# A change to a kernel

A Trainium2 kernel in raw Bass. Each change is traced through the code before it is run; then its result is given, and at the end why.

## The inputs

From the reference program:

~~~python
D_MODEL = 1024
BATCH = 1
SEQ = 256
DEPTH = 2
NUM_MIXERS = 4
RMS_EPS = 1e-6
ROPE_THETA = 500000.0
ATTN_BLOCK = 128
SSM_D_INNER = 2 * D_MODEL
SSM_HEAD_DIM = 64
SSM_N_HEADS = SSM_D_INNER // SSM_HEAD_DIM
SSM_D_STATE = 128
SSM_N_GROUPS = 8
SSM_CONV = 4
SSM_CHUNK = 128
SSM_BC_DIM = SSM_N_GROUPS * SSM_D_STATE
SSM_CONV_DIM = SSM_D_INNER + 2 * SSM_BC_DIM
SSM_IN_COLS = SSM_D_INNER + SSM_CONV_DIM + SSM_N_HEADS
SSM_DT_MIN = 0.001
SSM_DT_MAX = 0.1
MLA_N_HEADS = 16
MLA_Q_LORA = 3 * D_MODEL // 8
MLA_KV_LORA = D_MODEL // 4
MLA_NOPE_DIM = 128
MLA_ROPE_DIM = 64
MLA_V_DIM = 128
MLA_QK_DIM = MLA_NOPE_DIM + MLA_ROPE_DIM
MLA_WIDTH = MLA_N_HEADS * MLA_V_DIM
MLA_IN_COLS = MLA_Q_LORA + MLA_KV_LORA + MLA_ROPE_DIM + MLA_WIDTH
FOX_N_HEADS = 16
FOX_HEAD_DIM = 128
FOX_WIDTH = FOX_N_HEADS * FOX_HEAD_DIM
FOX_IN_COLS = 3 * FOX_WIDTH + FOX_N_HEADS + FOX_WIDTH
FOX_F_BIAS_MEAN = 3.0
DIL_CONFIGS = ((128, 1), (512, 4), (2048, 16))
DIL_N_HEADS = 8
DEPTH_2 = 1
def setup_inputs(seed=0):
    out = dict(first_inputs(seed))
    for name, value in second_inputs(seed + 1).items():
        if name != "x":
            out[name + "_2"] = value
    return out
def setup_inputs(seed=0):
    import zlib
    import numpy as np
    out = dict(_drawn_inputs(seed))
    spreads = {}
    factors = {'ssm_D': 5.974,
     'ssm_norm_w': 3.597,
     'mla_q_norm_w': 8.0,
     'mla_kv_norm_w': 8.0,
     'cmp_pos_k_2': 64.0,
     'cmp_pos_v_2': 23.49,
     'conv_b_2': 3.808,
     'conv_ln_g_2': 2.893,
     'conv_ln_b_2': 8.0,
     'b_conv_out_2': 4.987,
     'ffn_conv_b_2': 4.095,
     'g_ple_2': 21.632}
    for name, (base, spread) in spreads.items():
        noise = np.random.default_rng([zlib.crc32(name.encode()), seed]).standard_normal(out[name].shape)
        drawn = base * np.exp(spread * noise) if base else spread * noise
        out[name] = __import__('jax').numpy.asarray(drawn.astype(out[name].dtype))
    for name, factor in factors.items():
        out[name] = (out[name] * factor).astype(out[name].dtype)
    return out
~~~

## The kernel

This version passes the check below. Parts that the changes do not touch are left out, as marked.

~~~python
from contextlib import ExitStack
import numpy as np
import concourse.bass as bass
from concourse import mybir
P = 128
T = 256
TB = T // P
DM = 1024
KD = DM // P
EPS = 1e-6
SSM_DI, SSM_H, SSM_G, SSM_N = 2048, 32, 8, 128
SSM_PAIRS = SSM_DI // P
SSM_CT = (SSM_DI + 2 * SSM_G * SSM_N) // P
SSM_TAPS = 4
MLA_H, MLA_Q, MLA_KV, MLA_R, MLA_D = 16, 384, 256, 64, 128
NSA_G, NSA_J, NSA_D = 2, 4, 64
CMP_LEN, CMP_STRIDE, CMP_HID = 32, 16, 256
N_CMP = (T - CMP_LEN) // CMP_STRIDE + 1
CPAD = 32
NSA_UNITS = 16
GATES_BEFORE = [8, 9, 10, 11, 0, 1, 2, 3]
GATES_BETWEEN = {0: 4, 1: 5, 2: 6, 3: 7, 4: 12, 7: 13, 10: 14, 13: 15}
CONV_BETWEEN = {5: 0, 6: 1, 8: 2, 9: 3, 11: 4, 12: 5, 14: 6, 15: 7}
CONV_CT, CONV_TAPS = 4, 31
FF = 2816
KF = FF // P
FF_TAPS = 3
NEG = -1e30
MIX_TAPS = 5
NEWTON = 3
BLK = 8
SLAB = BLK * P
DT_COLS = 32
RAW_RING, PART_RING = 6, 6
PROJ_BANKS = 3
OWN_BANK = {("xbc2", 0): 6, ("xbc3", 0): 3, ("v1", 1): 6, ("v3", 1): 6, ("cv1", 0): 5}
LOAD_TILES, STORE_TILES = 2, 2
FINAL_DVE = 6
FIRST_SLABS = 2
FIRST_COLS = 8
WARM_UP = 20
PIECE = 512
STATIONARY_AT = 64
def weight_jobs():
    r = np.arange
    jobs = []
    def add(name, array, cols, consumer, kind="F", rows=None):
        jobs.append((name, array, np.asarray(cols), rows, kind, consumer))
    pad = lambda cols: np.concatenate([cols, np.full(P - len(cols), -1)])
    zero = SSM_DI
    add("dt", "ssm_in_w", pad(r(SSM_H) + 2 * SSM_DI + 2 * SSM_G * SSM_N), "dve")
    for c in range(SSM_CT):
        ch = conv_tile(c)
        add(f"xbc{c}", "ssm_in_w", zero + ch * P + r(P), "dve")
    for j in range(SSM_PAIRS):
        add(f"sz{j}", "ssm_in_w", j * P + r(P), "dve")
    for n in range(KD):
        add(f"so{n}", "ssm_out_w", n * P + r(P), "dve")
    for n in range(2):
        add(f"ckv{n}", "mla_in_w", MLA_Q + n * P + r(P), "dve")
    for n in range(3):
        add(f"cq{n}", "mla_in_w", n * P + r(P), "dve")
    kr = MLA_Q + MLA_KV + r(MLA_R)
    add("kr", "mla_in_w", np.concatenate([kr, kr]), "dve")
    zc = MLA_Q + MLA_KV + MLA_R
    def z_gate(h):
        add(f"mz{h}", "mla_in_w", zc + h * P + r(P), "dve")
    z_gate(0)
    z_gate(1)
    for n in range(4):
        cols = np.concatenate([(4 * n + i) * 2 * P + P + r(P) for i in range(4)])
        add(f"v{n}", "mla_ukv_w", cols, "act", "V")
    for i in range(MLA_H // 2):
        cols = np.concatenate([(2 * i + e) * 192 + P + r(MLA_R) for e in range(2)])
        add(f"qr{i}", "mla_uq_w", cols, "dve")
    def head(h):
        add(f"kn{h}", "mla_ukv_w", h * 2 * P + r(P), "act")
        add(f"qn{h}", "mla_uq_w", h * 192 + r(P), "act")
    head(0)
    head(1)
    for h in range(MLA_H):
        if h + 2 < MLA_H:
            head(h + 2)
            z_gate(h + 2)
    for n in range(KD):
        add(f"mo{n}", "mla_out_w", n * P + r(P), "dve")
    conv0 = 512 + 768 + 24
    merge0 = conv0 + 1024
    def merge_gate(n):
        add(f"mg{n}", "w_in_2", merge0 + n * P + r(P), "dve")
    for i in range(CONV_CT):
        add(f"cg{i}", "w_in_2", conv0 + 512 + i * P + r(P), "dve")
        add(f"cv{i}", "w_in_2", conv0 + i * P + r(P), "dve")
    for c in range(2):
        add(f"kvc{c}", "w_in_2", 512 + c * P + r(P), "dve")
    for j in range(NSA_J):
        cols = np.concatenate([g * 256 + j * 64 + r(64) for g in range(2)])
        add(f"nq{j}", "w_in_2", cols, "dve")
    add("ks", "w_in_2", 512 + 2 * P + r(P), "dve")
    add("kw", "w_in_2", 512 + 4 * P + r(P), "dve")
    add("vsw", "w_in_2", np.concatenate([512 + 3 * P + r(P), 512 + 5 * P + r(P)]), "act", "V")
    add("gates", "w_in_2", pad(512 + 768 + r(24)), "dve")
    merge_gate(GATES_BEFORE[0])
    add("hk", "w_cmp_k1_2", r(CMP_HID), "act", "C")
    for n in GATES_BEFORE[1:3]:
        merge_gate(n)
    add("hv", "w_cmp_v1_2", r(CMP_HID), "act", "C")
    for n in GATES_BEFORE[3:5]:
        merge_gate(n)
    for s in "kv":
        add(f"c{s}", f"w_cmp_{s}2_2", np.concatenate([r(64), r(64)]), "act")
    for n in GATES_BEFORE[5:]:
        merge_gate(n)
    for x in range(NSA_UNITS):
        if x in CONV_BETWEEN:
            add(f"yb{CONV_BETWEEN[x]}", "w_conv_out_2", CONV_BETWEEN[x] * P + r(P), "dve")
        if x in GATES_BETWEEN:
# ... lines 118 to 123 left out
    for i in range(KF):
        add(f"fg{i}", "w_up_2", i * P + r(P), "dve")
        add(f"fv{i}", "w_up_2", FF + i * P + r(P), "dve")
# ... lines 127 to 133 left out
    return jobs
def conv_tile(c):
    return c + SSM_PAIRS if c < 16 else c - 16
K_OF = {"ssm_in_w": 8, "ssm_out_w": 16, "mla_in_w": 8, "mla_uq_w": 3, "mla_ukv_w": 2, "mla_out_w": 16,
        "w_in_2": 8, "w_cmp_k1_2": 16, "w_cmp_v1_2": 16, "w_cmp_k2_2": 2, "w_cmp_v2_2": 2, "w_conv_out_2": 4,
        "w_o_nsa_2": 4, "w_out_2": 8, "w_up_2": 8, "w_down_2": KF, "w_ple_gate_2": 8, "w_ple_2": 2}
class Job:
    def __init__(self, name, kind, kt, wide, out, consumer, used):
        self.name, self.kind, self.kt, self.wide, self.out = name, kind, kt, wide, out
        self.consumer, self.used = consumer, used
        self.n_out = TB if kind == "V" else 1
        self.blocks = kt * wide
        self.at = [None] * kt
# ... lines 147 to 151 left out
SPLIT = {f"{name}0": [(f"{name}{n}", k0, k1) for k0, k1 in ((0, SO_EARLY), (SO_EARLY, 16)) for n in range(SO_FIRST)]
         for name in ("so", "mo")}
def plan():
    jobs, block, out = {}, 0, 0
# ... lines 156 to 158 left out
    for name, array, cols, _, kind, consumer in weight_jobs():
        kt, wide = K_OF[array], len(cols) // P
        j = jobs[name] = Job(name, kind, kt, wide, out, consumer, used[consumer])
# ... lines 162 to 167 left out
        elif not any(name == n for split in SPLIT.values() for n, _, _ in split):
            parts.append((name, 0, kt))
    last_use = {}
    for name, k0, k1 in parts:
        j = jobs[name]
        block += -block % j.wide
        for k in range(k0, k1):
# ... lines 175 to 178 left out
    for s, (name, k) in sorted(last_use.items()):
        j = jobs[name]
        if k == j.kt - 1:
# ... lines 182 to 185 left out
    return jobs, freed, done_with, releases, -(-block // BLK)
def output_banks(jobs):
    ring, bank, left_by = 0, [], []
    for j in jobs.values():
# ... lines 190 to 206 left out
CONST_COLS = {"ident": 0, "swap": 128, "mask_s": 256, "mask_t": 384, "cmp_add": 768, "cmp_ok": 896,
              "cos": 1024, "sin": 1280}
N_CONST = 1536
def build(nc, slabs_dram, vec_dram, const_dram, x_dram, p_dram, out_dram):
    f32, f32r, bf16, i32 = mybir.dt.float32, mybir.dt.float32r, mybir.dt.bfloat16, mybir.dt.int32
    ALU, ACT, AX = mybir.AluOpType, mybir.ActivationFunctionType, mybir.AxisListType
    jobs, freed, done_with, releases, n_slabs = plan()
    bank, left_by = output_banks(jobs)
    VC, n_vec = vector_columns()
    ctx = ExitStack()
    with ctx:
# ... lines 218 to 236 left out
        ident_b = sb("ident_b", [P, P], bf16)
        mask_s = sb("mask_s", [P, P], bf16)
        cmp_add = sb("cmp_add", [P, P], bf16)
        start_at(0)
        ones = sb("ones", [P, P])
        sqsum = sb("sqsum", [P, 2, T])
        late = sb("late", [P, T])
        ident = cst[:, 0:128]
# ... lines 245 to 265 left out
        uh, ul = ar("uh", [KD, T], f32r), ar("ul", [KD, T], f32r)
# ... lines 267 to 333 left out
        psum = [ctx.enter_context(nc.psum_tensor(f"ps{i}", [P, 512], f32)) for i in range(8)]
        PS_TR, PS_S, PS_Y, PS_M = psum[3], [psum[4], psum[5]], psum[6], psum[7]
# ... lines 336 to 350 left out
        def merge_gated(n):
            return PS_S[n % 2][:, T:2 * T]
        def merge_sum(n):
            return PS_S[n % 2][:, 0:T]
# ... lines 355 to 368 left out
        class Norm:
            count = squares = adds = scaled = parts = 0
            def __init__(self, src, kt, width, gain, ready, hi=None, lo=None, out=None, sqb=None, summed=False,
                         late=False, squared=True, groups=1, pool_low=False):
                self.src, self.kt, self.width, self.gain, self.ready = src, kt, width, gain, ready
                self.hi, self.lo, self.out, self.summed, self.late = hi, lo, out, summed, late
# ... lines 375 to 382 left out
                Norm.squares += kt if squared else 0
                Norm.adds += kt - 1 if summed and squared else 0
                Norm.scaled += 1 if late else kt
                Norm.parts += kt if hi else 0
        tile_of = lambda t: (lambda k: t[:, k, :])
        def evac(name):
            return lambda k: (f"{freed[jobs[f'{name}{k}'].out][0]}_evac", freed[jobs[f"{name}{k}"].out][1])
        sum_acc = PS_M
        into_u = dict(hi=tile_of(uh), lo=tile_of(ul), summed=True, late=True)
# ... lines 392 to 401 left out
        n_kv = Norm(tile_of(ckr), 2, MLA_KV, "kvnorm", evac("ckv"), tile_of(ckh), tile_of(ckl),
                    sqb=lambda k: sq[:, 4 + k, :])
        n_q = Norm(tile_of(cqr), 3, MLA_Q, "qnorm", evac("cq"), tile_of(cqh), tile_of(cql))
        n_fin1 = Norm(tile_of(h), 8, DM, "final1", evac("mo"), out=tile_of(h), summed=True, squared=False)
        n_mix = Norm(tile_of(h), 8, DM, None, evac("mo"), sqb=lambda k: sq[:, 2 * (k % 4):2 * (k % 4) + 2, :], **into_u)
        n_mix.sum, n_mix.col, n_mix.root, n_fin1.root = sqsum[:, 1, :], TB, late_tok, root1
        n_fin1.t0, n_fin1.a0, n_mix.left, n_mix.read = n_mix.t0, n_mix.a0, n_fin1.left, n_fin1.read
        n_mix.d0, n_fin1.d0 = n_fin1.d0, n_fin1.d0 + 1
        n_mix.spread, n_fin1.spread = n_fin1.i, n_mix.i
        n_fin1.rstd = PS_TR[:, T:2 * T]
        n_ln = Norm(tile_of(ccv), CONV_CT, CONV_CT * P, "ln_g", lambda k: ("ln_centred", 1), out=lambda k: sq[:, k, :],
                    sqb=lambda k: sq[:, 4 + k, :])
        n_ffn = Norm(tile_of(h), 8, DM, "g_ffn", evac("wo"), **into_u)
        n_ple = Norm(tile_of(h), 8, DM, "g_ple", evac("fd"), **into_u)
        n_fin2 = Norm(tile_of(h), 8, DM, "g_final", lambda k: ("ple_added", k + 1), out=tile_of(outb), summed=True)
        def gain(n, k):
            if n is n_mix:
                return gain12[:, k:k + 1]
            name, at = n.gain if isinstance(n.gain, tuple) else (n.gain, 0)
            return v(name, at + k)
        def slab_cols(s):
            return BLK * DT_COLS if s == 0 else SLAB
        block = ctx.enter_context(nc.Block())
        @block.sync
        def _(sp_):
            for s in range(n_slabs):
                if s == 0:
                    sp_.dma_start(h[:, 0:LOAD_TILES, :], x_dram[:, 0:LOAD_TILES, :]).then_inc(sem("x_in0"), 16)
                    sp_.dma_start(vec[:, 0:FIRST_COLS], vec_dram[:, 0:FIRST_COLS]).then_inc(sem("gain_in"), 16)
                elif s == 1:
                    for i in range(LOAD_TILES, KD, LOAD_TILES):
                        sp_.dma_start(h[:, i:i + LOAD_TILES, :], x_dram[:, i:i + LOAD_TILES, :])\
                            .then_inc(sem(f"x_in{i // LOAD_TILES}"), 16)
                elif s == 4:
                    sp_.dma_start(cst[:], const_dram).then_inc(sem("const_in"), 16)
                    sp_.dma_start(vec[:, FIRST_COLS:], vec_dram[:, FIRST_COLS:]).then_inc(sem("vec_in"), 16)
                wait(sp_, "wl_ready", s - RAW_RING + 1)
                n = slab_cols(s)
                sp_.dma_start(raw[:, s % RAW_RING, 0:n], slabs_dram[s][:, 0:n]).then_inc(sem(f"slab_in{s % RAW_RING}"), 16)
                if s == jobs["fg8"].slab0:
                    wait(sp_, "dve_evac", freed[jobs["wo7"].out][1])
                    sp_.dma_start(pin[:], p_dram).then_inc(sem("p_in"), 16)
            for k in (0, 2, FINAL_DVE, 4):
                if k < FINAL_DVE:
                    sp_.wait_ge(sem("norm_scaled"), n_fin2.d0 + k + STORE_TILES)
                else:
                    sp_.wait_ge(sem("final_rest"), KD - FINAL_DVE)
                sp_.dma_start(out_dram[:, k:k + STORE_TILES, :], outb[:, k:k + STORE_TILES, :])\
                    .then_inc(sem("stored"), 16)
            sp_.wait_ge(sem("stored"), 16 * (KD // STORE_TILES))
        @block.gpsimd
        def _(pool):
            pool.wait_ge(sem("wl_ready"), FIRST_SLABS)
            for s in range(FIRST_SLABS, n_slabs):
                pool.wait_ge(sem("wh_ready"), s + 1)
                nc.gpsimd.tensor_tensor(wl[:, s % PART_RING, :], raw[:, s % RAW_RING, :],
                                        wh[:, s % PART_RING, :].bitcast(f32), ALU.subtract).then_inc(sem("wl_ready"), 1)
                for g, n in enumerate(n_grp[:-1]):
                    if s == jobs["sz0"].slab0 + 2 * g + 8:
                        pool.wait_ge(sem("norm_sq"), n.t0 + 2)
                        nc.gpsimd.tensor_tensor(n.sqb(0), n.sqb(0), n.sqb(1), ALU.add).then_inc(sem("sq_paired"), 1)
                for g, n in enumerate(n_grp):
                    if s == jobs["sz0"].slab0 + min(2 * g + 10, 2 * SSM_G + 5):
                        for k in range(n.kt):
                            pool.wait_ge(sem("norm_hi"), n.p0 + k + 1)
                            nc.gpsimd.tensor_tensor(n.lo(k), n.sqb(k), n.hi(k).bitcast(f32), ALU.subtract)\
                                .then_inc(sem("norm_lo"), 1)
            pool.wait_ge(sem("final_copy"), 1)
            for k in range(FINAL_DVE, KD):
                pool.wait_ge(sem("final_gain"), k - FINAL_DVE + 1)
                nc.gpsimd.tensor_tensor(outb[:, k, :], outb[:, k, :], late[:], ALU.mult).then_inc(sem("final_rest"), 1)
# ... lines 473 to 481 stand in the diff
                        who, n = freed[left_by[o]]
                        wait(pe, f"{who}_evac", n)
# ... lines 484 to 489 stand in the diff
                    b = j.at[k]
                    s = b // BLK
                    if s == 1 and b % BLK < BLK // 2:
                        pe.wait_ge(sem("wl_half"), 1)
                    elif s >= seen[0]:
                        pe.wait_ge(sem("wl_ready"), s + 1)
                        seen[0] = s + 1
                    c = (b % BLK) * width
                    w_h = wh[:, s % PART_RING, c:c + n_cols]
                    w_l = wl[:, s % PART_RING, c:c + n_cols]
                    for t, o in enumerate(outs):
                        first, last = k == 0, k == j.kt - 1
                        if j.kind == "F":
                            a_h, a_l = hi(k), lo(k)
                            res = o[0:width, 0:a_h.shape[-1]]
                            nc.tensor.matmul(res, w_h, a_h, start=first, stop=False)
                            nc.tensor.matmul(res, w_l, a_h, start=False, stop=False)
                            ins = nc.tensor.matmul(res, w_h, a_l, start=False, stop=last)
                        else:
                            rows = slice(t * P, (t + 1) * P)
                            a_h, a_l = hi(k)[:, rows], lo(k)[:, rows]
                            res = o[:, 0:n_cols]
                            nc.tensor.matmul(res, a_h, w_h, start=first, stop=False)
                            nc.tensor.matmul(res, a_h, w_l, start=False, stop=False)
                            ins = nc.tensor.matmul(res, a_l, w_h, start=False, stop=last)
                        if last:
                            ins.then_inc(sem("proj_done"), 1)
                    if (name, k) in releases:
                        ins.then_inc(sem("slab_done"), 1)
            def norm_sum(n):
                wait(pe, "norm_scaled", n.left)
                if n.summed:
                    pe.wait_ge(sem("sq_added"), n.a0 + n.kt - 1)
                per = n.kt // n.groups
                for c in range(n.groups * TB):
                    g, b = divmod(c, TB)
                    for k in range(1) if n.summed else range(g * per, (g + 1) * per):
                        if b == 0 and not n.summed:
                            wait(pe, "norm_sq", n.t0 + k + 1)
                        src = n.sum if n.summed else n.sqb(k)
                        ins = nc.tensor.matmul(PS_M[:, n.col + c:n.col + c + 1], src[:, b * P:(b + 1) * P], ones[:, 0:1],
                                               start=n.summed or k == g * per, stop=n.summed or k == (g + 1) * per - 1)
                ins.then_inc(sem("norm_sum"), 1)
            def group_sum(g):
                n = n_grp[g]
                wait(pe, "norm_scaled", n.left)
                pe.wait_ge(sem("sq_paired"), g + 1)
                for b in range(TB):
                    ins = nc.tensor.matmul(PS_M[:, n.col + b:n.col + b + 1], n.sqb(0)[:, b * P:(b + 1) * P], ones[:, 0:1],
                                           start=True, stop=True)
                ins.then_inc(sem("norm_sum"), 1)
            def norm_spread(n):
                pe.wait_ge(sem("norm_root"), n.i + 1)
                for b in range(n.groups * TB):
                    ins = nc.tensor.transpose(n.rstd[:, b * P:(b + 1) * P], n.root[:, b:b + 1].broadcast_to([P, P]), ident)
                ins.then_inc(sem("norm_spread"), 1)
            def norm(n):
                norm_sum(n)
                norm_spread(n)
            def parts_ready(n):
                return lambda k: wait(pe, "norm_lo", n.p0 + k + 1)
            def parts_then_sum(*norms):
                def ready(k):
                    wait(pe, "norm_lo", norms[-1].p0 + k + 1)
                    if k == KD - 1:
                        for n in norms:
                            norm_sum(n)
                return ready
            u = lambda k: uh[:, k, :]
            u_lo = lambda k: ul[:, k, :]
            pe.wait_ge(sem("memset"), 2)
            for _ in range(WARM_UP):
                nc.tensor.matmul(PS_TR[:, 0:P], ones[:], ones[:], start=True, stop=True)
            project("dt", u, u_lo, parts_ready(n_ssm))
            for c in range(SSM_CT):
                project(f"xbc{c}", u, u_lo)
                if c == 0:
                    norm_sum(n_ssm)
                elif c == 1:
                    pe.wait_ge(sem("const_in"), 16)
                    norm_spread(n_ssm)
                if c == 19:
                    pe.wait_ge(sem("dt_scan"), 8)
                    pe.wait_ge(sem("masks"), 1)
                    for i, src in enumerate((dtT, acr)):
                        for b in range(TB):
                            o = PS_TR[:, (2 * i + b) * SSM_H:(2 * i + b + 1) * SSM_H]
                            ins = nc.tensor.transpose(o, src[0:SSM_H, b * P:(b + 1) * P], ident[0:SSM_H, 0:SSM_H])
                    ins.then_inc(sem("dt_tr"), 1)
            def x_transpose(j):
# ... lines 580 to 583 left out
                for b in range(TB):
                    ins = nc.tensor.transpose(PS_TR[:, b * P:(b + 1) * P], xs[:, j, b * P:(b + 1) * P], ident)
                ins.then_inc(sem("x_tr"), 1)
            def decay_pair(hd):
                for e in range(2):
# ... lines 589 to 591 left out
                    for c in (0, 2):
                        nc.tensor.matmul(PS_S[e][:, c * P:(c + 1) * P], mask_s[:], ident_b[:], start=c == 0, stop=False,
                                         skip_group_check=True)
                for e in range(2):
                    r_ = slice(64 * e, 64 * e + 64)
                    nc.tensor.matmul(PS_S[e][:, 0:3 * P], sel[r_, hd + e:hd + e + 1].broadcast_to([64, P]), acp[r_, :],
# ... lines 598 to 618 left out
            project("sz0", u, u_lo)
            decay_pair(0)
            for j in range(SSM_PAIRS - 1):
                project(f"sz{j + 1}", u, u_lo)
# ... lines 623 to 633 left out
            def so_part(n, k0, k1, between=()):
                def ready(k):
# ... lines 636 to 639 left out
                project_part(f"so{n}", tile_of(ynh), tile_of(ynl), k0, k1, ready)
# ... lines 641 to 648 left out
            for n in range(SO_FIRST, KD):
                project(f"so{n}", tile_of(ynh), tile_of(ynl))
            for i, n in enumerate(["ckv0", "ckv1", "cq0", "cq1", "cq2", "kr"]):
                project(n, u, u_lo, parts_then_sum(n_mla) if i == 0 else None)
                if n == "ckv1":
                    norm_spread(n_mla)
                elif n == "cq1":
                    norm_sum(n_kv)
            norm_spread(n_kv)
            project("mz0", u, u_lo)
            norm_sum(n_q)
            project("mz1", u, u_lo)
            def rope_swap(i):
                if i:
                    pe.wait_ge(sem("rope_copied"), i)
                else:
                    pe.wait_ge(sem("dve_evac"), freed[jobs["kr"].out][1])
# ... lines 666 to 670 left out
            for n in range(4):
                if n == 1:
                    wait(pe, "gated", SSM_PAIRS)
                project(f"v{n}", tile_of(ckh), tile_of(ckl), parts_ready(n_kv) if n == 0 else None)
                if n == 0:
                    norm_spread(n_q)
            for i in range(8):
                project(f"qr{i}", tile_of(cqh), tile_of(cql), parts_ready(n_q) if i == 0 else None)
                if i:
                    rope_swap(i)
            def scores(p):
                wait(pe, "act_evac", freed[jobs[f"qn{2 * p + 1}"].out][1])
# ... lines 683 to 687 left out
                for b in range(TB):
                    for e in range(2):
                        r_ = slice(64 * e, 64 * e + 64)
                        nc.tensor.matmul(PS_S[e][:, cols[b]], qr[r_, p, b * P:(b + 1) * P], kr[r_, 0:(b + 1) * P],
                                         start=b == 0, stop=False, skip_group_check=True)
                for e in range(2):
                    for b in range(TB):
                        nc.tensor.matmul(PS_S[e][:, cols[b]], qn[:, e, b * P:(b + 1) * P], kn[:, e, 0:(b + 1) * P],
                                         start=False, stop=False, skip_group_check=True)
                    for d in (0, 2):
                        ins = nc.tensor.matmul(PS_S[e][:, d * P:(d + 1) * P], ident_b[:], mask_s[:], start=False,
                                               stop=True, skip_group_check=True)
                    ins.then_inc(sem("score"), 1)
            def prob_transpose(hd):
# ... lines 702 to 705 left out
                for c in range(3):
                    ins = nc.tensor.transpose(PS_TR[:, c * P:(c + 1) * P], pn[:, hd % 2, c * P:(c + 1) * P], ident)
                ins.then_inc(sem("prob_tr"), 1)
            def values(hd):
# ... lines 710 to 713 left out
                elif hd == 1:
                    wait(pe, "norm_scaled", n_q.d0 + n_q.kt)
# ... lines 716 to 719 left out
            def head_proj(hd):
                project(f"kn{hd}", tile_of(ckh), tile_of(ckl))
                project(f"qn{hd}", tile_of(cqh), tile_of(cql))
# ... lines 723 to 726 left out
            for p in range(MLA_H // 2 - 1):
                for hd in (2 * p, 2 * p + 1):
                    head_proj(hd + 2)
                    project(f"mz{hd + 2}", u, u_lo)
# ... lines 731 to 734 left out
            def mo_part(n, k0, k1, between=()):
                def ready(k):
# ... lines 737 to 740 left out
                project_part(f"mo{n}", tile_of(ogh), tile_of(ogl), k0, k1, ready)
# ... lines 742 to 747 left out
            for n in range(SO_FIRST, KD):
                project(f"mo{n}", tile_of(ogh), tile_of(ogl))
            for i in range(CONV_CT):
                project(f"cg{i}", u, u_lo, parts_then_sum(n_fin1, n_mix) if i == 0 else None)
# ... lines 752 to 755 left out
                project(f"cv{i}", u, u_lo)
# ... lines 757 to 759 left out
            for n in ["kvc0", "kvc1", "nq0", "nq1", "nq2", "nq3", "ks", "kw", "vsw", "gates",
                      f"mg{GATES_BEFORE[0]}"]:
                project(n, u, u_lo)
            wait(pe, "norm_scaled", n_fin1.d0 + KD)
            wait(pe, "gates_sig", 1)
            for b in range(TB):
                ins = nc.tensor.transpose(PS_TR[:, b * P:(b + 1) * P], gT[:, b * P:(b + 1) * P], ident)
            ins.then_inc(sem("gates_tr"), 1)
            project("hk", tile_of(cxh), tile_of(cxl), lambda k: pe.wait_ge(sem("cmp_lo"), 1))
            for n in GATES_BEFORE[1:3]:
                project(f"mg{n}", u, u_lo)
            project("hv", tile_of(cxh), tile_of(cxl))
            project(f"mg{GATES_BEFORE[3]}", u, u_lo)
            pe.wait_ge(sem("act_evac"), freed[jobs["hv"].out][1])
            pe.wait_ge(sem("gates_read"), 1)
            for n in range(2):
                ins = nc.tensor.transpose(PS_TR[:, n * P:(n + 1) * P], hg[:, n * P:(n + 1) * P], ident)
            ins.then_inc(sem("cmp_hid_tr"), 1)
            project(f"mg{GATES_BEFORE[4]}", u, u_lo)
            for i, s in enumerate("kv"):
                project(f"c{s}", (lambda k, i=i: hgh[:, k, 64 * i:64 * i + 64]), (lambda k, i=i: hgl[:, k, 64 * i:64 * i + 64]),
                        lambda k: pe.wait_ge(sem("cmp_hid_lo"), 1))
            project(f"mg{GATES_BEFORE[5]}", u, u_lo)
            pe.wait_ge(sem("act_evac"), freed[jobs["cv"].out][1])
            nc.tensor.transpose(PS_TR[:, 0:P], vcT[:, :], ident).then_inc(sem("vc_tr"), 1)
            def conv_mean():
                pe.wait_ge(sem("conv_tap"), CONV_CT * (CONV_TAPS + 1))
                for k in range(CONV_CT):
                    ins = nc.tensor.matmul(conv_avg, ones[:], ccv[:, k, :], start=k == 0, stop=k == CONV_CT - 1)
                ins.then_inc(sem("ln_sum"), 1)
            def cmp_scores(j):
# ... lines 791 to 795 left out
                nc.tensor.matmul(cmp_logits, ident_b[:], cmp_add[:], start=False, stop=True,
                                 skip_group_check=True).then_inc(sem("cmp_score"), 1)
            def pair_scores(p):
                j, ty = divmod(p, 2)
                if p == 0:
                    for n in ("nq3", "ks", "kw"):
                        wait(pe, "dve_evac", freed[jobs[n].out][1])
# ... lines 803 to 806 left out
                for b in range(TB):
                    cols = slice(0, P) if b == 0 else slice(P, 3 * P)
                    for g in range(NSA_G):
                        r_ = slice(64 * g, 64 * g + 64)
                        nc.tensor.matmul(PS_S[g][:, cols], nq[r_, j, b * P:(b + 1) * P], key[r_, 0:(b + 1) * P],
                                         start=b == 0, stop=False, skip_group_check=True)
                for g in range(NSA_G):
                    for d in (0, 2):
                        ins = nc.tensor.matmul(PS_S[g][:, d * P:(d + 1) * P], ident_b[:], mask_n[:], start=False,
                                               stop=True, skip_group_check=True)
                    ins.then_inc(sem("nscore"), 1)
            def unit_transpose(x):
                wait(pe, "nprob_norm", x + 1)
                wait(pe, "nprob_tr_read", x)
                if x == 0:
                    wait(pe, "vc_read", 1)
                for c in range(3):
                    ins = nc.tensor.transpose(PS_TR[:, c * P:(c + 1) * P], npn[:, x % 4, c * P:(c + 1) * P], ident)
                ins.then_inc(sem("nprob_tr"), 1)
            def pair_accumulate(p):
                j, ty = divmod(p, 2)
                wait(pe, "nprob_tr_read", 2 * p + 2)
                if ty == 0:
                    wait(pe, "natt_lo", j)
                    pe.wait_ge(sem("ln_centred"), 1)
                for b in range(TB):
                    for g in range(NSA_G):
                        vcol = slice(ty * P + 64 * g, ty * P + 64 * g + 64)
                        ins = nc.tensor.matmul(PS_Y[64 * g:64 * g + 64, b * P:T], vsw[:, b, vcol],
                                               npT[:, g, b * T:T + b * P], start=ty == 0 and b == 0, stop=False,
                                               skip_group_check=True)
                ins.then_inc(sem("nvalue"), 1)
            def cmp_transpose(j):
                wait(pe, "cmp_prob", j + 1)
                nc.tensor.transpose(cmp_turned, cpn[:, :], ident).then_inc(sem("cmp_tr"), 1)
            def cmp_values(j):
                wait(pe, "cmp_tr_read", j + 1)
                for b in range(TB):
                    ins = nc.tensor.matmul(PS_Y[:, b * P:(b + 1) * P], vc[:, b, :], cpT[:], start=False, stop=b == 1,
                                           skip_group_check=True)
                ins.then_inc(sem("natt"), 1)
            cmp_scores(0)
            pair_scores(0)
            project(f"mg{GATES_BEFORE[6]}", u, u_lo)
            project(f"mg{GATES_BEFORE[7]}", u, u_lo)
            cmp_transpose(0)
            conv_mean()
            pair_scores(1)
            def sum_at_four(k):
                if k == 4:
                    pe.wait_ge(sem("cmp_tr_read"), 1)
                    norm_sum(n_ln)
            for x in range(NSA_UNITS):
                j, p = x // 4, x // 2
                unit_transpose(x)
                if x in CONV_BETWEEN:
                    project(f"yb{CONV_BETWEEN[x]}", tile_of(cnh), tile_of(cnl),
                            (lambda k: wait(pe, "conv_lo", k + 1)) if CONV_BETWEEN[x] == 0 else None)
                if x in GATES_BETWEEN:
                    project(f"mg{GATES_BETWEEN[x]}", u, u_lo, sum_at_four if x == 0 else None)
                if x == 1:
                    norm_spread(n_ln)
                elif x % 4 == 2 and j:
                    cmp_transpose(j)
                if x % 2:
                    pair_accumulate(p)
                    if p + 2 < NSA_UNITS // 2:
                        pair_scores(p + 2)
                if x % 4 == 3:
                    cmp_values(j)
                if x % 4 == 3 and j + 1 < NSA_J:
                    if j == 0:
                        pe.wait_ge(sem("conv_silu"), CONV_CT)
                    cmp_scores(j + 1)
            for n in range(KD):
# ... lines 882 to 890 stand in the diff
                project(f"fd{n}", tile_of(ffh), tile_of(ffl), (lambda k: wait(pe, "ff_lo", k + 1)) if n == 0 else None)
            for n in range(KD + 1):
                if n < KD:
                    project(f"pg{n}", u, u_lo, parts_then_sum(n_ple) if n == 0 else None)
                if n == 1:
                    norm_spread(n_ple)
                if n:
                    project(f"pw{n - 1}", tile_of(ph), tile_of(pl), (lambda k: wait(pe, "p_lo", 1)) if n == 1 else None)
            pe.wait_ge(sem("sq_added"), n_fin2.a0 + KD - 2)
            wait(pe, "norm_sq", n_fin2.t0 + KD)
            for b in range(TB):
                c = slice(b * P, (b + 1) * P)
                nc.tensor.matmul(PS_M[:, b:b + 1], n_fin2.sum[:, c], ones[:, 0:1], start=True, stop=False)
                ins = nc.tensor.matmul(PS_M[:, b:b + 1], n_fin2.sqb(KD - 1)[:, c], ones[:, 0:1], start=False, stop=True)
            ins.then_inc(sem("norm_sum"), 1)
            norm_spread(n_fin2)
            for b in range(TB):
                ins = nc.tensor.transpose(PS_TR[:, b * P:(b + 1) * P], root[:, b:b + 1].broadcast_to([P, P]), ident)
            ins.then_inc(sem("final_spread"), 1)
        @block.scalar
        def _(act):
            split = [0]
            chain = [0]
            def link(ins):
                chain[0] += 1
                ins.then_inc(sem("act_chain"), 1)
                act.wait_ge(sem("act_chain"), chain[0])
            def feed(name):
                feed_slabs(min(jobs[name].slab0 + PART_RING - 1, n_slabs - 1))
            def feed_slabs(last):
                while split[0] <= last:
                    s = split[0]
                    act.wait_ge(sem(f"slab_in{s % RAW_RING}"), 16 * (s // RAW_RING + 1))
                    if s >= PART_RING:
                        act.wait_ge(sem(done_with[s - PART_RING][0]), done_with[s - PART_RING][1])
                    n = slab_cols(s)
                    nc.scalar.activation(wh[:, s % PART_RING, 0:n], raw[:, s % RAW_RING, 0:n], ACT.Copy)\
                        .then_inc(sem("wh_ready"), 1)
                    split[0] += 1
            def output(name, t=0):
                feed(name)
                o = jobs[name].out + t
                act.wait_ge(sem("proj_done"), o + 1)
                return psum[bank[o]]
            def square(n, k):
                wait(act, *n.ready(k))
                nc.scalar.activation(n.sqb(k), n.src(k), ACT.Square).then_inc(sem("norm_sq"), 1)
            def squares(n):
                for k in range(n.kt):
                    square(n, k)
            def high(n, k):
                wait(act, *n.ready(k))
                nc.scalar.activation(n.hi(k), n.src(k), ACT.Copy, scale=gain(n, k)).then_inc(sem("norm_hi"), 1)
            def square_and_high(n, k):
                wait(act, *n.ready(k))
                if n is n_mix:
                    if k >= 4:
                        act.wait_ge(sem("sq_added"), n.a0 + max(1, k - 4))
                    pair = n.sqb(k) if k else sum_acc[:].rearrange("p (a t) -> p a t", a=2)
                    nc.scalar.activation(pair[:, 0, :], n.src(k), ACT.Square)
                    nc.scalar.activation(pair[:, 1, :], n.src(k), ACT.Square, scale=gain(n_fin1, k))\
                        .then_inc(sem("norm_sq"), 1)
                else:
                    nc.scalar.activation(n.sqb(k), n.src(k), ACT.Square).then_inc(sem("norm_sq"), 1)
                high(n, k)
            def feed_and_square(prefix, n):
                for k in range(KD):
                    feed(f"{prefix}{k}")
                    if k:
                        square_and_high(n, k - 1)
                square_and_high(n, KD - 1)
            def high_parts(n):
                for k in range(n.kt):
                    act.wait_ge(sem("norm_scaled"), n.d0 + k + 1)
                    nc.scalar.activation(n.hi(k), n.sqb(k), ACT.Copy).then_inc(sem("norm_hi"), 1)
# ... lines 966 to 971 left out
            link(nc.scalar.activation(sq[:, KD - 1, 0:1], ones[:, 0:1], ACT.Copy))
# ... lines 973 to 989 left out
            nc.scalar.activation(ident_b[:], ident, ACT.Copy)
            nc.scalar.activation(mask_s[:], cst[:, 256:384], ACT.Copy)
# ... lines 992 to 996 left out
            act.wait_ge(sem("dve_evac"), freed[jobs["dt"].out][1])
# ... lines 998 to 1003 left out
            for c in range(SSM_CT):
# ... lines 1005 to 1011 left out
                elif c == 27:
# ... lines 1013 to 1020 left out
            def decay_exp(hd):
                act.wait_ge(sem("decay"), hd + 1)
                o = PS_S[hd % 2]
# ... lines 1024 to 1037 left out
            for j in range(SSM_PAIRS):
# ... lines 1039 to 1043 left out
                wait(act, "dve_evac", freed[jobs[f"sz{j - 2}"].out][1] if j >= 2 else 0)
                nc.scalar.activation(zb[:, j % 2, :], psum[bank[jobs[f"sz{j}"].out]][:, 0:T], ACT.Tanh, scale=0.5)\
# ... lines 1046 to 1079 left out
            def prob(hd):
                act.wait_ge(sem("max"), hd + 1)
                o, s = PS_S[hd % 2], (MLA_D + MLA_R) ** -0.5
# ... lines 1083 to 1096 left out
            for p in range(MLA_H // 2):
# ... lines 1098 to 1102 left out
                for hd in (2 * p, 2 * p + 1):
# ... lines 1104 to 1108 left out
                    act.wait_ge(sem("dve_evac"), freed[jobs[f"mz{hd}"].out][1])
# ... lines 1110 to 1115 left out
            def scaled_output(name):
                feed(name)
                act.wait_ge(sem("dve_evac"), freed[jobs[name].out][1])
# ... lines 1119 to 1181 left out
            def conv_tanh(k0):
                wait(act, "conv_silu", k0)
                for k in (k0, k0 + 1):
# ... lines 1185 to 1190 left out
            def nprob(x):
                act.wait_ge(sem("nmax"), x + 1)
                o = PS_S[x % 2]
# ... lines 1194 to 1253 left out
            feed_and_square("wo", n_ffn)
            def ff_act(i):
                act.wait_ge(sem("ff_tap"), 2 * FF_TAPS * i + 2 * FF_TAPS - 1)
# ... lines 1257 to 1286 left out
        def _(dve):
# ... lines 1288 to 1292 left out
            def output(name, t=0):
                o = jobs[name].out + t
# ... lines 1295 to 1297 left out
            def scaled(n, k):
                dst = n.out(k) if n.out else n.sqb(k)
                r_ = n.rstd if n.groups == 1 else n.rstd[:, k * n.groups // n.kt * T:][:, 0:T]
                stt(dst, n.src(k), gain(n, k), r_, ALU.mult, ALU.mult).then_inc(sem("norm_scaled"), 1)
            def low_part(n, k):
                dve.wait_ge(sem("norm_hi"), n.p0 + k + 1)
                tt(n.lo(k), n.sqb(k), n.hi(k).bitcast(f32), ALU.subtract).then_inc(sem("norm_lo"), 1)
# ... lines 1305 to 1344 left out
            def taken(name):
                dve.wait_ge(sem("dve_evac"), freed[jobs[name].out][1])
            def norm_tiles(n):
                dve.wait_ge(sem("norm_spread"), n.spread + 1)
                for k in range(n.kt):
# ... lines 1350 to 1352 left out
                if not n.out and not n.pool_low:
                    for k in range(max(0, n.kt - 2), n.kt):
# ... lines 1355 to 1358 left out
            def add_square(n, k):
# ... lines 1360 to 1368 left out
                last = n.kt - 2 if n is n_fin2 else n.kt - 1
                tt(total if k == last else acc, acc, n.sqb(k), ALU.add).then_inc(sem("sq_added"), 1)
            def late_low(n, k):
                dve.wait_ge(sem("norm_hi"), n.p0 + k + 1)
                stt(n.lo(k), n.src(k), gain(n, k), n.hi(k).bitcast(f32), ALU.mult, ALU.subtract)\
                    .then_inc(sem("norm_lo"), 1)
            nc.vector.memset(ones[:], 1.0).then_inc(sem("memset"), 1)
# ... lines 1376 to 1406 left out
            def dt_part(c):
# ... lines 1408 to 1412 left out
                elif c == 2:
                    ins = ts(dtT[H, :], dtT[H, :], -1.0, None, ALU.add)
                elif c == 4:
                    ins = tt(dtT[H, :], sp[H, 2, :], dtT[H, :], ALU.subtract)
                elif c == 6:
                    ins = tt(dtT[H, :], dtT[H, :], sp[H, 3, :], ALU.add)
                elif c == 8:
                    ins = stt(dtT[H, :], sp[H, 0, :], 0.0, dtT[H, :], ALU.max, ALU.add)
                elif c == 10:
                    dve.wait_ge(sem("exp_a"), 1)
                    ins = ts(sp[H, 1, :], dtT[H, :], expa[H, :], -1.0, ALU.mult, ALU.mult)
                elif c == 12:
                    ins = ts(sp[H, 0, :], dtT[H, :], 0.0, 1.0, ALU.mult, ALU.add)
                elif c == 14:
# ... lines 1427 to 1444 left out
            for c in range(0, SSM_CT, 2):
# ... lines 1446 to 1450 left out
                elif c == 20:
# ... lines 1452 to 1456 left out
                elif c == 22:
# ... lines 1458 to 1466 left out
            def decayed(hd):
# ... lines 1468 to 1471 left out
                tt(mb[:, hd % HEADS, :], PS_S[hd % 2][:, 0:3 * P], cbs[:, g % 2, :], ALU.mult).then_inc(sem("decayed"), 1)
# ... lines 1473 to 1480 left out
            for j in range(SSM_PAIRS):
# ... lines 1482 to 1491 left out
                stt(szb[:, j % 2, :], zb[:, j % 2, :], 1.0, psum[bank[jobs[f"sz{j}"].out]][:, 0:T],
# ... lines 1493 to 1501 left out
            gained_before = {n.i: KD * i for i, n in enumerate((n_mla, n_mix, n_ffn, n_ple))}
            def add_to_residual(prefix, n):
                gained = [PS_S[0][:, 0:T], PS_S[0][:, T:2 * T]]
                def low(k):
                    dve.wait_ge(sem("norm_hi"), n.p0 + k + 1)
                    dve.wait_ge(sem("gained"), gained_before[n.i] + k + 1)
                    tt(n.lo(k), gained[k % 2], n.hi(k).bitcast(f32), ALU.subtract).then_inc(sem("norm_lo"), 1)
# ... lines 1509 to 1561 left out
            def mla_max(hd):
                dve.wait_ge(sem("score"), hd + 1)
                row_max(PS_S[hd % 2], mx, nm, hd, (MLA_D + MLA_R) ** -0.5, "max")
# ... lines 1565 to 1567 left out
            def prob_scale(hd):
# ... lines 1569 to 1571 left out
                ts(pn[:, hd % 2, 0:P], PS_S[hd % 2][:, 0:P], rr[:, hd % 2, 0:1], None, ALU.mult)
                ts(pn[:, hd % 2, P:3 * P], PS_S[hd % 2][:, P:3 * P], rr[:, hd % 2, 1:2], None, ALU.mult)\
# ... lines 1574 to 1620 left out
            for i in range(CONV_CT):
# ... lines 1622 to 1624 left out
                elif i == 2:
# ... lines 1626 to 1697 left out
            def conv_silu(k0):
                dve.wait_ge(sem("conv_tanh"), k0 + 2)
                for k in (k0, k0 + 1):
# ... lines 1701 to 1707 left out
            def nsa_max(x):
                dve.wait_ge(sem("nscore"), x + 1)
                bank = PS_S[x % 2]
# ... lines 1711 to 1714 left out
            def nprob_scale(x):
                j, ty, g = x // 4, x // 2 % 2, x % 2
                dve.wait_ge(sem("nprob"), x + 1)
                bank = PS_S[x % 2]
# ... lines 1719 to 1789 left out
            for n in range(KD):
# ... lines 1791 to 1797 left out
                dve.wait_ge(sem("dve_evac"), freed[jobs[f"ya{n}"].out][1])
                tt(merge_sum(n), merge_gated(n), mt[:, n, :], ALU.add).then_inc(sem("merged"), 1)
            merge_low(KD - 1)
            add_to_residual("wo", n_ffn)
# ... lines 1802 to 1804 left out
                    dve.wait_ge(sem("ff_tap"), 2 * FF_TAPS * ((c - 4) // 2 + 1))
# ... lines 1806 to 1816 left out
                        dve.wait_ge(sem("ff_tap"), 2 * FF_TAPS * i + 2 * t + e - 1)
# ... lines 1818 to 1820 left out
                dve.wait_ge(sem("ff_tap"), 2 * FF_TAPS * (i + 1))
# ... lines 1822 to 1846 left out
            for n in range(KD + 1):
                if n < KD:
                    wait(dve, "dve_evac", freed[jobs[f"pw{n - 2}"].out][1] if n >= 2 else 0)
                    take(f"pg{n}", psg[:, n % 2, :])
                if n:
# ... lines 1852 to 1855 left out
                    dve.wait_ge(sem("dve_evac"), freed[jobs[f"pw{n - 1}"].out][1])
# ... lines 1857 to 1888 left out
def pack_weights(inputs):
    jobs, _, _, _, n_slabs = plan()
    stream = np.zeros((n_slabs * BLK, P, P), np.float32)
    flat = {}
    for name, array, cols, rows, kind, _ in weight_jobs():
# ... lines 1894 to 1899 left out
        j = jobs[name]
        blocks = w.reshape(j.kt, P, j.wide, P).transpose(0, 2, 1, 3).reshape(j.blocks, P, P)
        for k in range(j.kt):
# ... lines 1903 to 1942 left out
def kernel(**inputs):
# ... lines 1944 to 1953 left out
    aps = [nc.dram_tensor(n, a.shape, mybir.dt.from_np(a.dtype), kind="ExternalInput").ap() for n, a in arrays.items()]
    out = nc.dram_tensor("out_fm", (P, KD, T), mybir.dt.float32, kind="ExternalOutput").ap()
# ... lines 1956 to 1959 left out
~~~

## The check

Each version is built for the chip and then run in the instruction-level simulator with its race detector on. The run must end, and the outputs must be finite and agree with the reference within bounds. A version can fail by a data race, a semaphore race, a deadlock, NaN or inf, wrong values, a read of memory that it has not written, or a refusal by the build. The simulator fills memory that was never written with NaN and refuses most reads of bytes that still belong to an earlier tile. The race detector takes semaphore waits and drains, with what follows from them, as order. Queue order serves between TensorE's matmuls and transposes, except in the row-tile case below; on another engine it does not order a compute instruction's write after an earlier compute instruction's read, whatever the distance. It also counts as data races, when nothing orders them, two engines on one PSUM bank and 32-partition quadrant, reads included; two matmuls from different row tiles of one tiling mode into one bank and quadrant; and two Pool instructions in which different Q7 cores both read or both write the same 16 partitions, the cores being counted from each operand's start partition. A wait on an engine's compute instruction covers its earlier compute instructions. Most reads of SBUF or PSUM bytes last written under another tensor's name are refused, padding included.

## Change 1, to the kernel above

~~~diff
--- before.py
+++ after.py
@@ -473,9 +473,9 @@
         @block.tensor
         def _(pe):
             seen = [0]
-            def project(name, hi, lo, ready=None):
-                project_part(name, hi, lo, 0, jobs[name].kt, ready)
-            def project_part(name, hi, lo, k0, k1, ready=None):
+            def project(name, hi, lo, ready=None, lead=None):
+                project_part(name, hi, lo, 0, jobs[name].kt, ready, lead)
+            def project_part(name, hi, lo, k0, k1, ready=None, lead=None):
                 j = jobs[name]
                 for o in range(j.out, j.out + j.n_out):
                     if left_by[o] is not None and k0 == 0:
@@ -484,6 +484,8 @@
                 outs = [psum[bank[j.out + t]] for t in range(j.n_out)]
                 width = DT_COLS if name == "dt" else P
                 n_cols = j.wide * width
+                if lead:
+                    lead(outs[0])
                 for k in range(k0, k1):
                     if ready:
                         ready(k)
@@ -882,9 +884,21 @@
                 project(f"ya{n}", tile_of(onh), tile_of(onl), (lambda k: wait(pe, "natt_lo", k + 1)) if n == 0 else None)
             for n in range(KD):
                 project(f"wo{n}", tile_of(mh), tile_of(ml), (lambda k: wait(pe, "merge_lo", k + 1)) if n == 0 else None)
+            def one_turned(o):
+                nc.tensor.transpose(o[:, 0:P], ident, ident)
+            def one_column(o):
+                nc.tensor.matmul(o[:, 0:1], ident, ones[:, 0:1], start=True, stop=True)
+            def half_stream(o):
+                nc.tensor.matmul(o[:, 0:P], uh[:, 0, 0:P], ul[:, 0, 0:P], start=True, stop=True)
+            def eight_columns(o):
+                nc.tensor.matmul(o[:, 0:8], uh[:, 0, 0:P], ul[:, 0, 0:8], start=True, stop=True)
+            def half_precise(o):
+                nc.tensor.matmul(o[:, 0:P], ident_b[:], mask_s[:], start=True, stop=True)
+            leads = [one_turned, one_column, half_stream, eight_columns, half_precise]
             for i in range(KF):
-                project(f"fg{i}", u, u_lo, parts_then_sum(n_ffn) if i == 0 else None)
-                project(f"fv{i}", u, u_lo)
+                project(f"fg{i}", u, u_lo, parts_then_sum(n_ffn) if i == 0 else None,
+                        leads[(i + i // 5) % 5] if i > 1 else None)
+                project(f"fv{i}", u, u_lo, None, leads[(i + i // 5 + 2) % 5] if i > 1 else None)
                 if i == 0:
                     norm_spread(n_ffn)
             for n in range(KD):
~~~

### Trace

1. The diff, hunk by hunk.
   - `project` and `project_part` gain an optional `lead` argument, default None.
   - `if lead: lead(outs[0])` stands after the bank wait and the computation of `outs`, and before the k loop with its `wl_ready` waits. It touches the projection's own PSUM bank.
   - Five lead functions are defined. They read `ident`, `ones`, `uh`, `ul`, `ident_b` and `mask_s`, and write columns 0:128, 0:1, 0:128, 0:8 and 0:128 of the bank.
   - The `fg`/`fv` loop passes a lead for i > 1. No semaphore, wait or buffer is added.

2. Argument passing. The existing `project_part` calls for `so` and `mo` pass at most `ready` as sixth argument, so `lead` stays None there. `fg0` and `fg1` get `None` from the conditional, and so do `fv0` and `fv1`. `fv` now passes `None, leads[...]`, which fills `ready` and `lead` in that order.

3. Indices by hand.
   - i = 2: fg takes (2+0)%5 = 2, `half_stream`. fv takes 4, `half_precise`.
   - i = 3: fg takes 3, `eight_columns`. fv takes 0, `one_turned`.
   - i = 4: fg takes 4, fv takes (4+0+2)%5 = 1, `one_column`.
   - i = 10: (10+2)%5 = 2, and fv (10+2+2)%5 = 4.
   - i = 21, the last as KF = 22: (21+4)%5 = 0, and fv (21+4+2)%5 = 2.
   All lie in 0..4, and all five leads are really issued.

4. Can a lead write the bank while its last occupant is still being read? Before `outs`, each output runs `wait(pe, f"{who}_evac", n)` whenever `left_by[o] is not None and k0 == 0`. Whole projections have k0 = 0, so that wait precedes the lead. Any `wl_ready` wait of the projection stands in the k loop, after the lead. That wait concerns Pool's low parts of the weights, while the evacuation wait concerns the bank's reader. By i = 2, `fg0`, `fv0`, `fg1` and `fv1` have gone through the ring of `PROJ_BANKS = 3`, so in a three-bank ring every bank has a recorded predecessor. The body of `output_banks` is left out, so the assignment itself cannot be recomputed. On the printed lines the reader is waited for.

5. Does the lead spoil the sum? The k = 0 step issues `matmul(res, w_h, a_h, start=first, ...)` with `first` true over columns 0:256, all 128 partitions. The Trainium skill, on PSUM, states that a `first_mm` matmul clears the written bits of the 2 KiB bank in the quadrants it writes and overwrites. Each lead's columns lie within 0:256, so its value is replaced. TensorE matmuls complete in program order, so the overwrite lands after the lead. The numbers read by the evacuation are unchanged.

6. Could the clearing harm another open group in the same bank? The projection itself issues a start into the same bank directly after. At most weight waits stand between the two, and no other PE instruction, because `ready` is None for i > 1. A group open at the lead would already be broken by the original start. The leads have `stop=True`, or are complete transposes, so no group is left pending.

7. Early wakeup of a reader. Evacuation waits `proj_done >= o + 1`, and only the last projection matmul increments it. The leads increment nothing, so counts and meanings stand. `slab_done` is equally untouched. No lead reads `wh` or `wl`, so slab reuse is not affected.

8. Reads of `uh` and `ul`. Their writers for this phase are ScalarE `high` and VectorE `late_low` of `n_ffn`. `fg0` waits `norm_lo` per k through `parts_then_sum`, which covers tile 0 of both, since `late_low` itself waits for `norm_hi`. The next writers are `n_ple`'s parts. They are ready on `evac("fd")`, whose `fd0` projection comes after every `fg` and `fv` on PE, so the evacuation of `fd0` covers all lead reads. No overwrite can meet a lead, and the names are the ones written.

9. Operand legality.
   - `one_turned` transposes fp32 `ident` into an fp32 bank, shape 128 by 128, as in `norm_spread`, which uses fp32 `root` with `ident`.
   - `one_column` is fp32 against `ones[:, 0:1]`, the dtype and shape pattern of `norm_sum`.
   - `half_stream` pairs f32r `uh` as stationary with f32r `ul`. V-kind projections also place f32r activations as stationary.
   - `eight_columns` streams an even 8 columns of f32r.
   - `half_precise` is bf16 by bf16 in the same order as `ident_b[:], mask_s[:]` in `scores`.
   All use 128 contraction rows and 128 output partitions, so no second row tile appears and no cross-tile PSUM conflict follows.

10. Do `ident`, `ones`, `ident_b` and `mask_s` still hold their own bytes in this phase? `ident` is used afterwards by `norm_spread(n_fin2)`, and `ones` by the last sums, so both live. `ident_b` is used through `cmp_scores(3)` and the last `pair_scores`. `mask_s` has its last printed use by name in MLA `scores`. Both are made with `sb`, in the run that ends in `cmp_add` just before `start_at(0)`, whereas phase tensors such as `uh` are made with `ar`. Their offsets, and those of the feed-forward buffers, are in lines left out, so a later overlay cannot be excluded outright. No printed allocation puts another name on them. ScalarE writes them once near its start, ordered to PE for earlier uses in the same queue.

11. Finite values. `mask_s` may carry the large `NEG`, which bf16 holds, and identity times it is finite or zero. The other products are of finite data. Nothing new reaches an output.

12. Weighing. The leads are surplus TensorE work into a bank already handed over, overwritten before `proj_done`. The riskiest new access is `half_precise` reading `mask_s` late. It rests on the `sb` allocation rather than on a printed offset. The riskiest new write is closed by `wait(pe, f"{who}_evac", n)` ahead of `lead(outs[0])`. The forecast is that the version passes, with the unseen layout as the remaining doubt.

Verdict before the run: it passes the check (chance of passing: 84 in 100).

### Result

The version passed the check.

## Why change 1 passed

A near version failed with a data race:

~~~text
PsumBankConflict: PSUM bank conflict (core 0): PE WRITE(ps5) and the earlier DVE WRITE(ps5) both use PSUM bank 5, partitions 0-31, and nothing orders them: the earlier instruction is DVE instruction #1232 and engine PE is only synchronized with DVE instructions through #1225.
[cut]
~~~

From that version to this one (the hunks that bear on the fault; one other is left out):

~~~diff
--- before.py
+++ after.py
@@ -475,7 +474,7 @@
         def _(pe):
             seen = [0]
-            def project(name, hi, lo, ready=None):
-                project_part(name, hi, lo, 0, jobs[name].kt, ready)
-            def project_part(name, hi, lo, k0, k1, ready=None):
+            def project(name, hi, lo, ready=None, lead=None):
+                project_part(name, hi, lo, 0, jobs[name].kt, ready, lead)
+            def project_part(name, hi, lo, k0, k1, ready=None, lead=None):
                 j = jobs[name]
                 for o in range(j.out, j.out + j.n_out):
@@ -486,4 +485,6 @@
                 width = DT_COLS if name == "dt" else P
                 n_cols = j.wide * width
+                if lead:
+                    lead(outs[0])
                 for k in range(k0, k1):
                     if ready:
@@ -884,27 +885,23 @@
             for n in range(KD):
                 project(f"wo{n}", tile_of(mh), tile_of(ml), (lambda k: wait(pe, "merge_lo", k + 1)) if n == 0 else None)
-            def pause(kind):
-                o = PS_S[1]
-                if kind == 0:
-                    nc.tensor.transpose(o[:, 0:P], ident, ident)
-                elif kind == 1:
-                    nc.tensor.matmul(o[:, 0:1], ident, ones[:, 0:1], start=True, stop=True)
-                elif kind == 2:
-                    nc.tensor.matmul(o[:, 0:P], uh[:, 0, 0:P], ul[:, 0, 0:P], start=True, stop=True)
-                elif kind == 3:
-                    nc.tensor.matmul(o[:, 0:8], uh[:, 0, 0:P], ul[:, 0, 0:8], start=True, stop=True)
-                else:
-                    nc.tensor.matmul(o[:, 0:P], ident_b[:], mask_s[:], start=True, stop=True)
+            def one_turned(o):
+                nc.tensor.transpose(o[:, 0:P], ident, ident)
+            def one_column(o):
+                nc.tensor.matmul(o[:, 0:1], ident, ones[:, 0:1], start=True, stop=True)
+            def half_stream(o):
+                nc.tensor.matmul(o[:, 0:P], uh[:, 0, 0:P], ul[:, 0, 0:P], start=True, stop=True)
+            def eight_columns(o):
+                nc.tensor.matmul(o[:, 0:8], uh[:, 0, 0:P], ul[:, 0, 0:8], start=True, stop=True)
+            def half_precise(o):
+                nc.tensor.matmul(o[:, 0:P], ident_b[:], mask_s[:], start=True, stop=True)
+            leads = [one_turned, one_column, half_stream, eight_columns, half_precise]
             for i in range(KF):
-                project(f"fg{i}", u, u_lo, parts_then_sum(n_ffn) if i == 0 else None)
-                project(f"fv{i}", u, u_lo)
+                project(f"fg{i}", u, u_lo, parts_then_sum(n_ffn) if i == 0 else None,
+                        leads[(i + i // 5) % 5] if i > 1 else None)
+                project(f"fv{i}", u, u_lo, None, leads[(i + i // 5 + 2) % 5] if i > 1 else None)
                 if i == 0:
                     norm_spread(n_ffn)
-                else:
-                    pause((i + i // PAUSES) % PAUSES)
             for n in range(KD):
                 project(f"fd{n}", tile_of(ffh), tile_of(ffl), (lambda k: wait(pe, "ff_lo", k + 1)) if n == 0 else None)
-                if n < PAUSES:
-                    pause(n)
             for n in range(KD + 1):
                 if n < KD:
~~~

The weak spot is the bank a surplus TensorE instruction writes while another engine may still be on it. Each lead writes `outs[0]`, the projection's own bank, and `lead(outs[0])` stands after `wait(pe, f"{who}_evac", n)`, which holds PE until the previous occupant has been evacuated. The projection's `start=first` matmul over columns 0:256 then replaces what the lead left, before `proj_done` rises.

The near version's `pause` wrote a fixed `o = PS_S[1]`, which is `psum[5]`, with no wait in front of it. Its message names exactly that bank: a PE write to ps5 against an earlier DVE write, DVE instruction #1232, with PE synchronized only through #1225. Which `pause` call and which DVE line form the pair is not printed. The merge writes `merge_sum(n)` in `PS_S[n % 2]` are not the pair: they precede `add_to_residual("wo", n_ffn)` on VectorE, and `fg0` has waited for all of that norm's `norm_lo` before the first `pause`. `gained` uses only `PS_S[0]`. The likely writer is therefore the feed-forward work on VectorE, in lines left out.

The deciding rule is the check's: two engines on one PSUM bank and quadrant need an order. The Trainium skill's PSUM page describes the same collision as a hardware error, so the near version's hazard is real there. Whether it would collide on a given chip run is not run.

The trace in hindsight. The forecast was right, and step 4 decided it: the evacuation wait precedes the lead.

Step 6 holds: for i > 1 `ready` is None, so at most weight waits stand between a lead and the projection's own start.

Step 8 misnames a writer. The printed VectorE writer of the low parts for `n_ffn` is `low` inside `add_to_residual("wo", n_ffn)`, not `late_low`. It also waits for `norm_hi` and raises `norm_lo`, so the step's conclusion stands.

Steps 4 and 10 rest on left-out lines: the body of `output_banks`, and the offsets of `ident_b`, `mask_s` and the feed-forward buffers. The pass settles both doubts for the simulator: the banks were ordered, and `mask_s` still held its own bytes at its late read.

To carry over. When surplus matmuls are added to a TensorE stream, check for each PSUM bank they write that a wait on that bank's last reader or writer on another engine stands before them; discarding the result does not excuse the access.
